# A change to a kernel

A Trainium2 kernel in Tile for eight cores. Each change is traced through the code before it is run; then its result is given, and at the end why.

## The inputs

From the reference program:

~~~python
D_MODEL = 1024
BATCH = 1
SEQ = 1024
DEPTH = 1
GLA_HEADS = 4
GLA_HEAD_K = 64
GLA_HEAD_V = 128
GLA_DK = GLA_HEADS * GLA_HEAD_K
GLA_DV = GLA_HEADS * GLA_HEAD_V
GLA_GATE_RANK = 16
GLA_GATE_TAU = 16.0
GLA_CHUNK = 64
GLA_NORM_EPS = 1e-5
RWKV_HEADS = 8
RWKV_HEAD = 64
RWKV_DIM = RWKV_HEADS * RWKV_HEAD
RWKV_DECAY_RANK = 64
RWKV_ICLR_RANK = 64
RWKV_GATE_RANK = 128
RWKV_GN_EPS = 64e-5
ATT_HEADS = 8
ATT_HEAD = 64
ATT_DIM = ATT_HEADS * ATT_HEAD
DILATED_PATTERNS = ((128, 1), (512, 4), (2048, 16))
ATT_BLOCK = 128
N_BRANCH = 3
FFN_HIDDEN = -(-8 * D_MODEL // (3 * 256)) * 256
LN_EPS = 1e-5
DEEPNORM_ALPHA = (2 * DEPTH) ** 0.25
DEEPNORM_BETA = (8 * DEPTH) ** -0.25
GLA_WIDTHS = (GLA_DK, GLA_DK, GLA_DV, GLA_GATE_RANK, GLA_DV)
RWKV_WIDTHS = (RWKV_DIM, RWKV_DIM, RWKV_DIM, RWKV_DECAY_RANK, RWKV_ICLR_RANK, RWKV_GATE_RANK)
ATT_WIDTHS = (ATT_DIM, ATT_DIM, ATT_DIM)
RWKV_IN = sum(RWKV_WIDTHS)
D_IN = sum(GROUP_WIDTHS)
_first_inputs = setup_float32
~~~

The reference program's inputs, by name, type and shape, before any split over the cores:

~~~text
x: bfloat16 [1, 1024, 1024]
c: bfloat16 [1, 1024]
w_ada: bfloat16 [1, 1024, 6144]
b_ada: bfloat16 [1, 6144]
w_in: bfloat16 [1, 1024, 7952]
gla_w_alpha: bfloat16 [1, 16, 256]
gla_b_alpha: bfloat16 [1, 256]
gla_norm_g: bfloat16 [1, 128]
rwkv_mu: bfloat16 [1, 1792]
rwkv_w0: bfloat16 [1, 512]
rwkv_w_up: bfloat16 [1, 64, 512]
rwkv_a0: bfloat16 [1, 512]
rwkv_a_up: bfloat16 [1, 64, 512]
rwkv_g_up: bfloat16 [1, 128, 512]
rwkv_k_k: bfloat16 [1, 512]
rwkv_k_a: bfloat16 [1, 512]
rwkv_r_k: bfloat16 [1, 8, 64]
rwkv_gn_g: bfloat16 [1, 512]
rwkv_gn_b: bfloat16 [1, 512]
w_branch: bfloat16 [1, 3, 512, 1024]
w_out: bfloat16 [1, 1024, 1024]
ln1_g: bfloat16 [1, 1024]
ln1_b: bfloat16 [1, 1024]
ffn_w1: bfloat16 [1, 1024, 5632]
ffn_w2: bfloat16 [1, 2816, 1024]
ln2_g: bfloat16 [1, 1024]
ln2_b: bfloat16 [1, 1024]
~~~

## The kernel

This version passes the check below. Parts that the changes do not touch are left out, as marked.

~~~python
import numpy as np
import ml_dtypes
import concourse.bass as bass
import concourse.tile as tile
from concourse import mybir
from concourse.libnrt import PhysicalAddress, get_dma_mask_from_physical, logical_to_physical_core_id
DEBUG = False
DBGN = []
BF = mybir.dt.bfloat16
F32 = mybir.dt.float32
ALU = mybir.AluOpType
ACT = mybir.ActivationFunctionType
AX = mybir.AxisListType
ET = mybir.EngineType
GROUPS = [list(range(8))]
ALPHA = 2.0 ** 0.25
C0 = float(np.exp(-0.5))
HEAD8 = ("core_a", "core_b", "hbm")
PAIR4 = ("core_a", "core_b")
R0 = 1552
A0 = 3344
G0 = 4880
def input_shard_spec():
    return {
        "gla_w_alpha": (None, None, PAIR4),
        "gla_b_alpha": (None, PAIR4),
        "rwkv_w0": (None, HEAD8),
        "rwkv_w_up": (None, None, HEAD8),
# ... lines 29 to 36 left out
def _bf(a):
    return np.asarray(a, np.float32).astype(ml_dtypes.bfloat16)
def _host_consts():
# ... lines 40 to 43 left out
    X = same & (j < i)
    I = same & (j <= i)
    L = same & (j > i)
# ... lines 47 to 65 left out
    def logn(dist):
        n = ((dist >= 0) & (dist <= 128)).astype(np.float32)
        n += (dist >= 0) & (dist <= 512) & (dist % 4 == 0)
        n += (dist >= 0) & (dist % 16 == 0)
        return np.where(n > 0, np.log(np.maximum(n, 1)), -30000.0)
    a = p[:, None]
    b = p[None, :]
    ms = np.concatenate([logn(128 * d + a - b) for d in range(7, -1, -1)], 1)
    am = ms
    t = np.arange(1024)
    al = np.stack(
        [np.stack([2.0 ** -(h + 1) * (t // 128) * 128, 2.0 ** -(h + 1) * (t % 128)]) for h in range(8)]
    )
    return _bf(small), _bf(am), _bf(al)
def kernel(tc, ins, outs):
    nc = tc.nc
    DBGN.clear()
    ins = {n: a[tuple(slice(None) for _ in a.shape)] for n, a in ins.items()}
    V, S, P, T = nc.vector, nc.scalar, nc.gpsimd, nc.tensor
    def dbg(name, ap):
        if DEBUG:
            d = nc.dram_tensor("dbg_" + name, list(ap.shape), ap.dtype, kind="Internal")
            nc.sync.dma_start(out=d[tuple(slice(None) for _ in ap.shape)], in_=ap)
            DBGN.append("dbg_" + name)
    small_np, am_np, al_np = _host_consts()
    small_d = nc.inline_tensor(small_np, "c_small")
    am_d = nc.inline_tensor(am_np, "c_am")
    al_d = nc.inline_tensor(al_np, "c_al")
    pid = nc.sync.partition_id()
    pidv = nc.vector.partition_id()
    wi = ins["w_in"][0].rearrange("(k p) n -> p k n", p=128)
    def mm(out, lhsT, rhs, start=True, stop=True):
        T.matmul(out, lhsT, rhs, start=start, stop=stop)
    from contextlib import ExitStack
    es = ExitStack()
    with es:
        cp = es.enter_context(tc.sbuf_pool(name="cp", bufs=1))
# ... lines 103 to 107 left out
        def pm(shape, dt=F32, tag="m", name="pm"):
            return ps.tile(shape, dt, tag=tag, bufs={"m": 1, "r": 2, "s": 2, "a": 2, "g": 1}[tag], name=name)
        KB = 1024
        def bt(off_kb, shape, name, dt=BF):
            return big.tile(shape, dt, offset=int(off_kb * KB), name=name)
        c2 = cp.tile([128, 8], BF, name="c2")
        nc.scalar.dma_start(out=c2[:], in_=ins["c"][0].rearrange("(k p) -> p k", p=128))
        csm = cp.tile([128, 384 + 512 + 256 + 384 + 64], BF, name="csm")
# ... lines 116 to 123 left out
        i64 = csm[:, 1536:1600]
        wav = ins["w_ada"][0].rearrange("(k p) n -> p k n", p=128)
        wada1 = bt(0, [128, 8, 256], "wada1")
        brow1 = cp.tile([1, 256], BF, name="brow1")
        brow2 = cp.tile([1, 512], BF, name="brow2")
        wada2 = bt(86, [128, 8, 512], "wada2")
        xb = bt(12, [128, 8, 1024], "xb")
        xv = ins["x"][0].rearrange("(t p) d -> p t d", p=128)
        wraw = bt(28, [128, 8, 192], "wraw")
        wO = bt(31, [128, 8, 320], "wO")
        wL = bt(42, [128, 8, 128], "wL")
        wQK = bt(44, [128, 8, 128], "wQK")
        wga = cp.tile([128, 8, 16], BF, name="wga")
        walpha = cp.tile([16, 64], BF, name="walpha")
        balpha = cp.tile([1, 64], BF, name="balpha")
        mub = cp.tile([128, 192], BF, name="mub")
        mucb = cp.tile([128, 2], BF, name="mucb")
        blk = cp.tile([128, 128], BF, name="blk")
        P.memset(blk[:], 0.0)
        wa0 = cp.tile([1, 128], BF, name="wa0")
        ln8 = cp.tile([8, 2, 128], BF, name="ln8")
        gup = cp.tile([128, 512], BF, name="gup")
        am = cp.tile([128, 1024], BF, name="am")
        QT = mix.tile([66, 1024], BF, name="QT")
        KT = mix.tile([66, 1024], BF, name="KT")
        P.memset(QT[64:66, :], 1.0)
        xo = row.tile([128, 1024], BF, name="xo")
        def bcast(src, n, name, pool=cp, eng=None):
            t_ = pool.tile([128, n], BF, name=name)
            (eng or nc.sync).dma_start(out=t_[:], in_=src.partition_broadcast(128))
            return t_
        ones = cp.tile([1, 128], BF, name="ones")
        P.memset(ones[:], 1.0)
        onec = cp.tile([128, 1], BF, name="onec")
        P.memset(onec[:], 1.0)
        nhalf = cp.tile([128, 8], F32, name="nhalf")
        P.memset(nhalf[:], -0.5)
        modm1 = cp.tile([128, 2], F32, name="modm1")
        cth = cp.tile([128, 8], F32, name="cth")
        S.activation(cth[:], c2[:], ACT.Tanh, scale=0.5)
        ct2 = cp.tile([128, 8], F32, name="ct2")
        V.scalar_tensor_tensor(out=ct2[:], in0=cth[:], scalar=1.0, in1=c2[:], op0=ALU.add, op1=ALU.mult)
        cT = cp.tile([128, 8], BF, name="cT")
        V.tensor_scalar(cT[:], ct2[:], 0.5, None, ALU.mult)
        def modpart(w, brow, n, out):
            pmod = pm([128, 8], name="pmod", tag="g")
            for b in range(n):
                for k in range(8):
                    mm(pmod[:, b:b + 1], w[:, k, 128 * b:128 * b + 128], cT[:, k:k + 1], start=(k == 0), stop=False)
                mm(pmod[:, b:b + 1], brow[:, 128 * b:128 * b + 128], ones[:, 0:1], start=False, stop=True)
            V.tensor_copy(out=out, in_=pmod[:, 0:n])
        def allgather(dst, src, pat, stream):
            with tc.collective(replica_groups=GROUPS, shared_outs=[dst], sems=1, stream=stream) as cc:
                (recv,) = cc.sems
                n = cc.remote_dma_broadcast_einops(dst, src, remote_sem=recv, repeat=pat)
                cc.wait_inc(recv, n, acquire=[dst])
        def alltoall(dst, src, stream):
            with tc.collective(replica_groups=GROUPS, shared_outs=[dst], sems=1, stream=stream) as cc:
                (recv,) = cc.sems
                n = cc.remote_dma_broadcast_einops(dst, src, remote_sem=recv, rearrange="R P S F -> S P R F")
                cc.wait_inc(recv, n, acquire=[dst])
        sy = nc.sync
        hp = pid // 2
        with tc.manual_schedule(engines={ET.SP}):
            sy.dma_start(out=wada1[:], in_=wav[:, :, bass.ds(pid * 256, 256)])
            sy.dma_start(out=brow1[:], in_=ins["b_ada"][:, bass.ds(pid * 256, 256)])
            sy.dma_start(out=xo[:], in_=ins["x"][0, bass.ds(pid * 128, 128), :])
            modpart(wada1, brow1, 2, modm1[:])
            for q in range(2):
                sy.dma_start(out=xb[:, 2 * q:2 * q + 2, :], in_=xv[:, 2 * q:2 * q + 2, :])
            V.tensor_copy(out=wL[0:1, 0, 0:1], in_=modm1[0:1, 0:1])
            sy.dma_start(out=wL[:], in_=wi[:, :, R0 + 1536:R0 + 1664])
            for q in range(3):
                sy.dma_start(out=wraw[:, :, 64 * q:64 * q + 64], in_=wi[:, :, bass.ds(pid * 64 + (R0 + 512 * q), 64)])
            for q in range(3):
                sy.dma_start(
                    out=mub[:, 64 * q:64 * q + 64],
                    in_=ins["rwkv_mu"][0, bass.ds(pid * 64 + 512 * q, 64)].partition_broadcast(128),
                )
            sy.dma_start(out=mucb[:, 0:1], in_=ins["rwkv_mu"][0, 1536:1664].rearrange("(p o) -> p o", o=1))
            sy.dma_start(out=mucb[:, 1:2], in_=ins["rwkv_mu"][0, 1664:1792].rearrange("(p o) -> p o", o=1))
            for q in range(2, 4):
                sy.dma_start(out=xb[:, 2 * q:2 * q + 2, :], in_=xv[:, 2 * q:2 * q + 2, :])
            sy.dma_start(out=csm[:, 128:1600], in_=small_d[:, 128:1600])
            sy.dma_start(out=blk[0:64, 0:64], in_=ins["rwkv_w_up"][0])
            sy.dma_start(out=blk[64:128, 64:128], in_=ins["rwkv_a_up"][0])
            sy.dma_start(out=wa0[:, 0:64], in_=ins["rwkv_w0"])
            sy.dma_start(out=wa0[:, 64:128], in_=ins["rwkv_a0"])
            kkb = bcast(ins["rwkv_k_k"][0], 64, "kkb")
            kab = bcast(ins["rwkv_k_a"][0], 64, "kab")
            rkb = bcast(ins["rwkv_r_k"][0, 0], 64, "rkb")
            gngb = bcast(ins["rwkv_gn_g"][0], 64, "gngb")
            gnbb = bcast(ins["rwkv_gn_b"][0], 64, "gnbb")
            sy.dma_start(out=wga[:], in_=wi[:, :, 1024:1040])
            sy.dma_start(out=walpha[:], in_=ins["gla_w_alpha"][0])
            sy.dma_start(out=balpha[:], in_=ins["gla_b_alpha"])
            sy.dma_start(out=wO[:, :, 64:128], in_=wi[:, :, bass.ds(pid * 64 + 512, 64)])
            sy.dma_start(out=wO[:, :, 128:192], in_=wi[:, :, bass.ds(pid * 64 + (A0 + 1024), 64)])
            sy.dma_start(out=wO[:, :, 192:256], in_=wi[:, :, bass.ds(hp * 64, 64)])
            sy.dma_start(out=wO[:, :, 256:320], in_=wi[:, :, bass.ds(hp * 64 + 256, 64)])
            sy.dma_start(out=wQK[:, :, 0:64], in_=wi[:, :, bass.ds(pid * 64 + A0, 64)])
            sy.dma_start(out=wQK[:, :, 64:128], in_=wi[:, :, bass.ds(pid * 64 + (A0 + 512), 64)])
            sy.dma_start(out=am[:], in_=am_d[:, :])
            sy.dma_start(out=KT[64:66, :], in_=al_d[bass.ds(pid, 1), :, :].rearrange("o r t -> (o r) t"))
            sy.dma_start(out=wada2[:], in_=wav[:, :, bass.ds(pid * 512 + 2048, 512)])
            sy.dma_start(out=brow2[:], in_=ins["b_ada"][:, bass.ds(pid * 512 + 2048, 512)])
            wglo = bt(102, [128, 8, 128], "wglo")
            sy.dma_start(out=wglo[:], in_=wi[:, :, R0 + 1664:R0 + 1792])
            sy.dma_start(out=gup[:], in_=ins["rwkv_g_up"][0])
            ngb = bcast(ins["gla_norm_g"][0], 128, "ngb")
            sy.dma_start(out=ln8[:, 0, :], in_=ins["ln1_g"][0].rearrange("(k p) -> k p", p=128))
            sy.dma_start(out=ln8[:, 1, :], in_=ins["ln1_b"][0].rearrange("(k p) -> k p", p=128))
            wgt = bt(94, [128, 8, 448], "wgt")
            for n in range(3):
                sy.dma_start(out=wgt[:, :, 128 * n:128 * n + 128], in_=wi[:, :, bass.ds(pid * 128 + (G0 + 1024 * n), 128)])
            sy.dma_start(out=wgt[:, :, 384:448], in_=wi[:, :, bass.ds(pid * 64 + 1040, 64)])
            wbr = bt(46, [128, 12, 1024], "wbr")
            for n in range(3):
                sy.dma_start(out=wbr[:, 4 * n:4 * n + 4, :], in_=ins["w_branch"][0, n].rearrange("(k p) d -> p k d", p=128))
            wo = bt(70, [128, 8, 1024], "wo")
            wov = ins["w_out"][0].rearrange("(k p) d -> p k d", p=128)
            for i_ in range(2):
                sy.dma_start(out=wo[:, 4 * i_:4 * i_ + 4, :], in_=wov[:, 4 * i_:4 * i_ + 4, :])
        def rsqrt(out, in_, n):
            P.tensor_tensor(out=out, in0=in_, in1=nhalf[:, 0:n], op=ALU.pow)
        mod1 = cp.tile([128, 8, 2], F32, name="mod1")
        allgather(mod1[:], modm1[:], "R p f -> S p R f", "mod1")
        mod1f = mod1[:].rearrange("p a b -> p (a b)")
        sh1 = mod1f[:, 0:8]
        sc1p = cp.tile([128, 8], F32, name="sc1p")
        uT = bt(104, [128, 8, 1026], "uT")
        P.memset(uT[:, :, 0:1], 0.0)
        uo = row.tile([128, 8, 130], BF, name="uo")
        plown = cp.tile([128, 128], BF, name="plown")
        def own_raw():
            px = pm([128, 8, 128], BF, tag="a", name="pxo")
            for k in range(8):
                T.transpose(px[:, k, :], xo[:, 128 * k:128 * k + 128], ident)
            V.tensor_copy(out=uo[:, :, 1:129], in_=px[:])
        def own_mod():
            for k in range(8):
                us = uo[:, k, 1:129]
                if k % 2 == 0:
                    V.tensor_scalar(us, us, sc1p[:, k:k + 1], sh1[:, k:k + 1], ALU.mult, ALU.add)
                else:
                    S.activation(us, us, ACT.Identity, bias=sh1[:, k:k + 1], scale=sc1p[:, k:k + 1])
            pl = pm([128, 128], name="pl", tag="m")
            for k in range(8):
                mm(pl[:], wL[:, k, :], uo[:, k, 1:129], start=(k == 0), stop=(k == 7))
            return pl
        def make_u(h):
            for t in range(4 * h, 4 * h + 4):
                px = pm([128, 8, 128], BF, tag="r" if t % 4 < 2 else "s", name="px")
                for k in range(8):
                    T.transpose(px[:, k, :], xb[:, t, 128 * k:128 * k + 128], ident)
                if t % 2 == 0:
                    V.tensor_copy(out=uT[:, :, 1 + 128 * t:129 + 128 * t], in_=px[:])
                else:
                    S.copy(uT[:, :, 1 + 128 * t:129 + 128 * t], px[:])
            if h == 0:
                V.tensor_scalar(sc1p[:], mod1f[:, 8:16], 1.0, None, ALU.add)
                pl = own_mod()
            for k in range(8):
                us = uT[:, k, 1 + 512 * h:513 + 512 * h]
                if k % 3 < 2:
                    V.tensor_scalar(us, us, sc1p[:, k:k + 1], sh1[:, k:k + 1], ALU.mult, ALU.add)
                else:
                    S.activation(us, us, ACT.Identity, bias=sh1[:, k:k + 1], scale=sc1p[:, k:k + 1])
            if h == 0:
                S.copy(plown[:], pl[:])
        def b4(ap):
            return ap.unsqueeze(1).to_broadcast([128, 4, ap.shape[-1]])
        me_off = {"_": 0}
        def me(shape, name, dt=BF, bufs=2):
            if name not in me_off:
                n = int(np.prod(shape[1:])) * (2 if dt == BF else 4)
                me_off[name] = me_off["_"]
                me_off["_"] += -(-n // 32) * 32 * bufs
                assert me_off["_"] <= 46 * KB
            return big.tile(shape, dt, name="me_" + name, tag="me_" + name, bufs=bufs, offset=me_off[name])
        def mt(shape, name, dt=BF, bufs=2):
            return mix.tile(shape, dt, name=name, bufs=bufs)
        EO = (slice(0, 64), slice(64, 128))
        yo = me([128, 8, 64], "yo", bufs=1)
        Ms = me([128, 9, 64], "Ms", bufs=1)
        pL = mix.tile([128, 1026], BF, name="pL")
        P.memset(pL[:, 0:1], 0.0)
        laT = mix.tile([128, 1024], BF, name="laT")
        ptr = mix.tile([128, 8, 192], BF, name="ptr")
        pto = mix.tile([128, 8, 320], BF, name="pto")
        pmu = bt(36, [128, 8, 192], "pmu")
        def lora():
            lt = mix.tile([128, 1024], BF, name="lt")
            V.tensor_scalar(lt[:], pL[:, 1:1025], muc[:, 2:3], None, ALU.mult)
            V.scalar_tensor_tensor(out=laT[:], in0=pL[:, 0:1024], scalar=muc[:, 0:1], in1=lt[:], op0=ALU.mult, op1=ALU.add)
            S.activation(laT[0:64, :], laT[0:64, :], ACT.Tanh)
        def comp():
            pga = pm([16, 1024], BF, name="pga", tag="g")
            for k in range(8):
                T.transpose(pga[:, 128 * k:128 * k + 128], wga[:, k, :], ident)
            wgaT = cp.tile([16, 1024], BF, name="wgaT")
            V.tensor_copy(out=wgaT[:], in_=pga[:])
            pz = pm([128, 8, 64], name="pz", tag="g")
            for k in range(8):
                mm(pz[:, k, :], wgaT[:, 128 * k:128 * k + 128], walpha[:])
            V.tensor_copy(out=wO[:, :, 0:64], in_=pz[:])
        def rkv(h):
            pps = []
            for t in (4 * h, 4 * h + 2):
                pp = pm([128, 2, 192], name="pp", tag="a")
                pps.append((t, pp))
                for i_ in range(2):
                    for k in range(8):
                        mm(pp[:, i_, :], uT[:, k, 1 + 128 * (t + i_):129 + 128 * (t + i_)], wraw[:, k, :], start=(k == 0), stop=(k == 7))
            pras = []
            for t, pp in pps:
                V.tensor_tensor(out=pmu[:, t:t + 2, :], in0=pp[:], in1=mub[:].unsqueeze(1).to_broadcast([128, 2, 192]), op=ALU.mult)
                pra = mix.tile([128, 2, 192], BF, name="pra", bufs=2)
                S.copy(pra[:], pp[:])
                pras.append(pra)
            for (t, _), pra in zip(pps, pras):
                p2 = pm([128, 2, 192], name="pp2", tag="m")
                for i_ in range(2):
                    mm(p2[:, i_, :], shm, pmu[:, t + i_, :], start=True, stop=(t + i_ == 0))
                    if t + i_:
                        mm(p2[:, i_, :], cor, pmu[:, t + i_ - 1, :], start=False, stop=True)
                V.tensor_tensor(out=ptr[:, t:t + 2, :], in0=p2[:], in1=pra[:], op=ALU.add)
        RW = []
        def prep(h):
# ... lines 353 to 391 left out
            def b2(ap):
                return ap.unsqueeze(2).to_broadcast([128, 4, 2, 64])
            RA = mt([128, 4, 4, 64], "RA")
            V.tensor_tensor(out=RA[:, :, 0:3:2, :], in0=b2(kkn[:]), in1=b2(ex[:, 0]), op=ALU.mult)
            V.tensor_tensor(out=RA[:, :, 1, :], in0=r, in1=ex[:, 1], op=ALU.mult)
            BK = mt([128, 4, 2, 64], "BK")
# ... lines 398 to 414 left out
            GB = mt([128, 4, 2, 64], "GB")
# ... lines 416 to 420 left out
            GK = mt([128, 4, 2, 64], "GK")
            V.tensor_tensor(out=GK[:], in0=gK[:].rearrange("p t (a b) -> p t a b", a=2), in1=mK.unsqueeze(1).to_broadcast([128, 4, 2, 64]), op=ALU.mult)
            BH = mt([128, 4, 2, 64], "BH")
# ... lines 424 to 428 left out
            G = mt([128, 4], "G", F32)
# ... lines 430 to 433 left out
        def bonus(h):
            d_ = RW[h]
            rkp = mt([128, 4, 64], "rkp", bufs=1)
            P.tensor_tensor(out=rkp[:], in0=d_["r"], in1=d_["bk"][:, :, 1, :], op=ALU.mult)
            P.tensor_tensor(out=rkp[:], in0=rkp[:], in1=b4(rkb[:]), op=ALU.mult)
            bon = mt([128, 4], "bon", F32)
            V.tensor_reduce(bon[:], rkp[:], AX.X, ALU.add)
            bv = mt([128, 4, 64], "bv")
            P.tensor_tensor(out=bv[:], in0=d_["v"], in1=bon[:].unsqueeze(2).to_broadcast([128, 4, 64]), op=ALU.mult)
            P.tensor_tensor(out=bv[:], in0=bv[:], in1=b4(gnbb[:]), op=ALU.add)
            d_["bv"] = bv
        def inverse(h):
            d_ = RW[h]
            GB = d_["GB"]
            LT = me([128, 6, 4, 64], "LT", bufs=2)
            V.tensor_tensor(out=LT[:, 0], in0=GB[:, :, 0, :], in1=b4(lvl[:, 0, :]), op=ALU.mult)
            XD = me([128, 2, 4, 64], "XD", bufs=4)
# ... lines 451 to 461 left out
            )
            pa = pm([128, 4, 64], name="pa", tag="rs"[h])
            for t in range(4):
                for e in range(2):
                    mm(pa[EO[e], t, :], d_["GK"][EO[e], t, 1, :], d_["vc"][EO[e], t, :])
            S.copy(d_["RA"][:, :, 3, :], pa[:])
            for s in range(1, 6):
                pzz = pm([128, 4, 64], name="pzz", tag="rs"[h])
                for t in range(4):
                    for e in range(2):
                        mm(pzz[EO[e], t, :], LT[EO[e], s, t, :], XD[EO[e], 1, t, :])
                Z = me([128, 4, 64], "Z", bufs=2)
                S.copy(Z[:], pzz[:])
                n_ = 2 if s < 5 else 1
                pXD = pm([128, 2, 4, 64], name="pXD", tag="rs"[h])
                for t in range(4):
                    for e in range(2):
                        mm(pXD[EO[e], 0, t, :], Z[EO[e], t, :], XD[EO[e], 0, t, :])
                        if n_ == 2:
                            mm(pXD[EO[e], 1, t, :], XD[EO[e], 0, t, :], Z[EO[e], t, :])
                XDn = me([128, 2, 4, 64], "XD", bufs=4)
                V.tensor_tensor(out=XDn[:, 0:n_], in0=pXD[:, 0:n_], in1=XD[:, 0:n_], op=ALU.add)
                XD = XDn
            X = XD[:, 0]
            d_["X"] = X
        def trans(h):
            d_ = RW[h]
            X, RA, GB, BH = d_["X"], d_["RA"], d_["GB"], d_["BH"]
            pw = pm([128, 4, 128], name="pw", tag="rs"[h])
            for t in range(4):
                for e in range(2):
                    mm(pw[EO[e], t, :], X[EO[e], t, :], RA[EO[e], t, 2:4, :])
            WU = me([128, 4, 2, 64], "WU", bufs=2)
            S.copy(WU[:], pw[:].rearrange("p t (a b) -> p t a b", a=2))
            pP = pm([128, 4, 64], name="pP", tag="rs"[h])
            for t in range(4):
                for e in range(2):
                    mm(pP[EO[e], t, :], WU[EO[e], t, 0, :], BH[EO[e], t, 0, :])
            PT = me([128, 4, 64], "PT", bufs=2)
            V.tensor_tensor(out=PT[:], in0=pP[:], in1=d_["dg"][:], op=ALU.add)
            d_.update(WU=WU, PT=PT)
        def chain(h):
            d_ = RW[h]
            WU, PT, GB, GK, BH, v, RA = (d_[n] for n in ("WU", "PT", "GB", "GK", "BH", "vc", "RA"))
            for t in range(4):
                for e in range(2):
                    c_ = 8 * h + 2 * t + e
                    if c_ == 15:
                        continue
                    o = EO[1 - e]
                    st = pm([128, 64], name="st", tag="rs"[h])
                    mm(st[o, :], BH[EO[e], t, 0, :], WU[EO[e], t, 1, :], start=True, stop=False)
                    mm(st[o, :], BH[EO[e], t, 1, :], v[EO[e], t, :], start=False, stop=(c_ == 0))
                    if c_ > 0:
                        mm(st[o, :], PT[EO[e], t, :], Ms[EO[e], c_ // 2, :], start=False, stop=True)
                    V.tensor_copy(out=Ms[o, (c_ + 1) // 2, :], in_=st[o, :])
            pF = pm([128, 4, 64], name="pF", tag="rs"[h])
            for t in range(4):
                for e in range(2):
                    mm(pF[EO[e], t, :], WU[EO[e], t, 0, :], GB[EO[e], t, 1, :], start=True, stop=False)
                    mm(pF[EO[e], t, :], RA[EO[e], t, 1, :], i64[EO[e]], start=False, stop=True)
            FT = me([128, 4, 64], "FT", bufs=2)
            S.copy(FT[:], pF[:])
            py = pm([128, 4, 64], name="py", tag="rs"[h])
            for t in range(4):
                for e in range(2):
                    c_ = 8 * h + 2 * t + e
                    mm(py[EO[e], t, :], GB[EO[e], t, 1, :], WU[EO[e], t, 1, :], start=True, stop=False)
                    mm(py[EO[e], t, :], GK[EO[e], t, 0, :], v[EO[e], t, :], start=False, stop=(c_ == 0))
                    if c_ > 0:
                        mm(py[EO[e], t, :], FT[EO[e], t, :], Ms[EO[e], c_ // 2, :], start=False, stop=True)
            ysq = me([128, 4, 64], "ysq", F32, bufs=1)
            S.activation(ysq[:], py[:], ACT.Square)
            ve = mt([128, 4], "ve", F32)
            V.tensor_reduce(ve[:], ysq[:], AX.X, ALU.add)
            V.tensor_scalar(ve[:], ve[:], 1.0 / 64, 64e-5, ALU.mult, ALU.add)
            rst = mt([128, 4], "rst", F32)
            rsqrt(rst[:], ve[:], 4)
            yv = me([128, 4, 64], "yv", BF, bufs=2)
            V.tensor_tensor(out=yv[:], in0=py[:], in1=rst[:].unsqueeze(2).to_broadcast([128, 4, 64]), op=ALU.mult)
            V.tensor_tensor(out=yv[:], in0=yv[:], in1=b4(gngb[:]), op=ALU.mult)
            V.tensor_tensor(out=yo[:, 4 * h:4 * h + 4, :], in0=yv[:], in1=d_["bv"][:], op=ALU.add)
        modm2 = cp.tile([128, 4], F32, name="modm2")
        modpart(wada2, brow2, 4, modm2[:])
        mod2 = cp.tile([128, 8, 4], F32, name="mod2")
        allgather(mod2[:], modm2[:], "R p f -> S p R f", "mod2")
        mod2f = mod2[:].rearrange("p a b -> p (a b)")
        def rt(shape, name, dt=BF):
            return row.tile(shape, dt, name=name)
        muc = cp.tile([128, 4], F32, name="muc")
        V.tensor_copy(out=muc[:, 0:2], in_=mucb[:])
        V.tensor_scalar(muc[:, 2:4], mucb[:], -1.0, 1.0, ALU.mult, ALU.add)
        kabn = cp.tile([128, 64], BF, name="kabn")
        V.tensor_scalar(kabn[:], kab[:], -1.0, None, ALU.mult)
        with tc.manual_schedule(engines={ET.PE, ET.DVE, ET.Activation}):
            own_raw()
            make_u(0)
            allgather(pL[:, 1:1025].rearrange("p (r f) -> p r f", r=8), plown[:], "R p f -> S p R f", "lora")
            rkv(0)
            lora()
            make_u(1)
            rkv(1)
        dbg("uT", uT[:, :, 0:1025])
        comp()
        for h in range(2):
            RW.append(prep(h))
            inverse(h)
            trans(h)
        dbg("ptr", ptr[:])
        chain_done = []
        bonus(0)
        chain(0)
        bonus(1)
        chain(1)
        dbg("yo", yo[:])
        ryt = rt([128, 8, 64], "ryt")
        alltoall(ryt[:], yo[:], "rwkv")
        V.tensor_scalar(wO[:, :, 192:256], wO[:, :, 192:256], 0.125, None, ALU.mult)
        V.tensor_scalar(wQK[:, :, 0:64], wQK[:, :, 0:64], 0.125, None, ALU.mult)
        for t in range(8):
            po_ = pm([128, 320], name="pp_o", tag="a" if t % 3 else "m")
            for k in range(8):
                mm(po_[:], uT[:, k, 1 + 128 * t:129 + 128 * t], wO[:, k, :], start=(k == 0), stop=False)
            mm(po_[:, 0:64], ones[:], balpha[:], start=False, stop=True)
            (S.copy if t % 2 else V.tensor_copy)(pto[:, t, :], po_[:])
        dbg("pto", pto[:])
        for h in range(2):
            pq = pm([128, 512], name="pq", tag="a")
            for k in range(8):
                mm(pq[:], wQK[:, k, :], uT[:, k, 1 + 512 * h:513 + 512 * h], start=(k == 0), stop=(k == 7))
            S.copy(QT[0:64, 512 * h:512 * h + 512], pq[0:64, :])
            V.tensor_copy(out=KT[0:64, 512 * h:512 * h + 512], in_=pq[64:128, :])
        V.tensor_copy(out=uo[:, :, 0:1], in_=uT[:, :, bass.ds(pidv * 128, 1)])
        dbg("mod1", mod1f)
        dbg("mod2", mod2f)
        go = me([128, 8, 64], "go", bufs=1)
        Ss = me([128, 9, 64], "Ss", bufs=1)
        na = me([128, 8, 64], "na", F32, bufs=1)
        z = pto[:, :, 0:64]
        V.scalar_tensor_tensor(out=na[:], in0=z, scalar=-1.0, in1=z, op0=ALU.mult, op1=ALU.min)
        S.activation(na[:], na[:], ACT.Exp)
        S.activation(na[:], na[:], ACT.Ln, bias=1.0)
        lga = me([128, 8, 64], "lga", bufs=1)
        V.scalar_tensor_tensor(out=lga[:], in0=z, scalar=0.0, in1=na[:], op0=ALU.min, op1=ALU.subtract)
        for h in range(2):
            hs = slice(4 * h, 4 * h + 4)
            gv, gq, gk = pto[:, hs, 64:128], pto[:, hs, 192:256], pto[:, hs, 256:320]
            lg = lga[:, hs, :]
            ge = me([128, 3, 4, 64], "ge", bufs=1)
            lgf = lg.rearrange("p a b -> p (a b)")
            pe = pm([128, 2, 256], name="pe2", tag="r")
            mm(pe[:, 0, :], tri[:, 1, :], lgf)
            mm(pe[:, 1, :], tri[:, 2, :], lgf)
            S.activation(ge[:, 0:2].rearrange("p a b c -> p a (b c)"), pe[:], ACT.Exp, scale=1.0 / 16)
            S.activation(ge[:, 2].rearrange("p b c -> p (b c)"), pe[:, 0, :], ACT.Exp, scale=-1.0 / 16)
            pg = pm([128, 8], name="pg2", tag="r")
            for t in range(4):
                for e in range(2):
                    mm(pg[EO[e], t:t + 1], lg[EO[e], t, :], onec[EO[e], :])
            Gg = mt([128, 4], "Gg", F32)
            S.activation(Gg[:], pg[:, 0:4], ACT.Exp, scale=1.0 / 16)
            dgg = me([128, 4, 64], "dgg", bufs=2)
            P.tensor_tensor(out=dgg[:], in0=b4(i64), in1=Gg[:].unsqueeze(2).to_broadcast([128, 4, 64]), op=ALU.mult)
            qk = me([128, 4, 2, 2, 64], "qk", bufs=1)
            def w2_(ap):
                return ap.unsqueeze(2).to_broadcast([128, 4, 2, 64])
            V.tensor_tensor(out=qk[:, :, 0], in0=w2_(gq), in1=w2_(ge[:, 0]), op=ALU.mult)
            V.tensor_tensor(out=qk[:, :, 1], in0=w2_(gk), in1=w2_(ge[:, 2]), op=ALU.mult)
            kh = me([128, 4, 64], "kh", bufs=2)
            P.tensor_tensor(out=kh[:], in0=gk, in1=ge[:, 1], op=ALU.mult)
            ptr_ = pm([128, 2, 512], BF, name="ptr_", tag="r")
            for t in range(4):
                for w in range(2):
                    T.transpose(ptr_[:, w, 128 * t:128 * t + 128], qk[:, t, w].rearrange("p a b -> p (a b)"), ident)
            qkT = me([128, 2, 512], "qkT", bufs=1)
            V.tensor_copy(out=qkT[:], in_=ptr_[:])
            pat = pm([128, 4, 64], name="pat", tag="r")
            aT = me([128, 4, 64], "aT", bufs=2)
            for t in range(4):
                for e in range(2):
                    sl = slice(128 * t + 64 * e, 128 * t + 64 * e + 64)
                    mm(pat[EO[e], t, :], qkT[EO[e], 1, sl], qkT[EO[e], 0, sl])
            V.tensor_tensor(out=aT[:], in0=pat[:], in1=b4(mB[:, 1, :]), op=ALU.mult)
            for t in range(4):
                for e in range(2):
                    c_ = 8 * h + 2 * t + e
# ... lines 648 to 670 left out
        P.tensor_copy(out=Va[:, :, 0:64], in_=pto[:, :, 128:192])
        for qh in range(2):
            pO = pm([128, 4, 66], name="pO", tag="m")
            for qb in range(4 * qh, 4 * qh + 4):
# ... lines 675 to 679 left out
                for b in range(nb):
                    w = min(512, n - 512 * b)
                    mo = 128 * (7 - qb) + 512 * b
                    pS = pm([128, 512], name="pS", tag="a")
                    mm(pS[:, 0:w], QT[:, qs], KT[:, 512 * b:512 * b + w])
                    V.tensor_tensor_reduce(
                        out=sm[:, 512 * b:512 * b + w], in0=pS[:, 0:w], in1=am[:, mo:mo + w], scale=1.0,
                        scalar=-1e30 if b == 0 else m2[:, 0:1], op0=ALU.add, op1=ALU.max, accum_out=m2[:, b:b + 1],
                    )
# ... lines 689 to 713 left out
        alltoall(rat[:], ao[:], "att")
        gsend = bt(86, [128, 8, 448], "gsend")
        for t in range(8):
            pgt = pm([128, 448], name="pgt", tag="s" if t in (3, 5, 7) else "g")
            for k in range(8):
                mm(pgt[:], uT[:, k, 1 + 128 * t:129 + 128 * t], wgt[:, k, :], start=(k == 0), stop=(k == 7))
            S.activation(gsend[:, t, :], pgt[:], ACT.Tanh, scale=0.5)
            V.scalar_tensor_tensor(out=gsend[:, t, 384:448], in0=gsend[:, t, 384:448], scalar=1.0, in1=pgt[:, 384:448], op0=ALU.add, op1=ALU.mult)
# ... lines 722 to 724 left out
        for k in range(8):
            mm(pgl[:, 0:129], wglo[:, k, :], uo[:, k, 0:129], start=(k == 0), stop=(k == 7))
        glp = rt([128, 130], "glp", F32)
        S.copy(glp[:, 0:129], pgl[:, 0:129])
# ... lines 729 to 734 left out
        pgu = pm([128, 512], name="pgu", tag="g")
        mm(pgu[:], sgl[:], gup[:])
        gT = rt([128, 512], "gT")
        V.tensor_copy(out=gT[:], in_=pgu[:])
        V.tensor_scalar(ngb[:], ngb[:], 0.5, None, ALU.mult)
        og = rt([128, 4, 128], "og")
        V.tensor_tensor(
            out=og[:].rearrange("p a (h c) -> p a h c", h=2),
            in0=gt[:, :, 384:448].rearrange("p (a h) c -> p a h c", h=2),
            in1=ngb[:].rearrange("p (h c) -> p h c", h=2).unsqueeze(1).to_broadcast([128, 4, 2, 64]),
            op=ALU.mult,
        )
        modb = cp.tile([128, 32], BF, name="modb")
        V.tensor_copy(out=modb[:], in_=mod2f)
        pln = pm([128, 16], BF, name="pln", tag="g")
        for a in range(2):
            T.transpose(pln[:, 8 * a:8 * a + 8], ln8[:, a, :], ident[0:8, 0:8])
        lnT = cp.tile([128, 16], F32, name="lnT")
        V.tensor_copy(out=lnT[:], in_=pln[:])
        s2p = cp.tile([128, 8], F32, name="s2p")
        V.tensor_scalar(s2p[:], mod2f[:, 16:24], 1.0, None, ALU.add)
        a2 = cp.tile([128, 8], F32, name="a2")
        V.tensor_tensor(out=a2[:], in0=lnT[:, 0:8], in1=s2p[:], op=ALU.mult)
        b2 = cp.tile([128, 8], F32, name="b2")
        V.tensor_tensor(out=b2[:], in0=lnT[:, 8:16], in1=s2p[:], op=ALU.mult)
        V.tensor_tensor(out=b2[:], in0=b2[:], in1=mod2f[:, 8:16], op=ALU.add)
        paced = []
        def load(out, in_):
            d_ = nc.sync.dma_start(out=out, in_=in_)
            if len(paced) >= 3:
                tc.add_manual_dep(
                    d_.ins, paced[-3].ins.name,
                    mybir.DependencyInfo(mybir.DependencyClass.Sync, mybir.DependencyReason.DATA), reason="paced loads",
                )
            paced.append(d_)
        mixs.close()
        late = es.enter_context(tc.sbuf_pool(name="late", bufs=1, reuse_waits="tile"))
        def lo(off, shape, name, dt=BF):
            return big.tile(shape, dt, name=name, offset=(104 + off) * KB)
        def lt_(shape, name, dt=BF):
            return late.tile(shape, dt, name=name)
        lnb = [None] * 4
        def lnload(q):
            nm = ("ln1_g", "ln1_b", "ln2_g", "ln2_b")[q]
            o_ = (116, 118, 102, None)[q]
            lnb[q] = bt(o_, [128, 1024], nm) if o_ else lt_([128, 1024], nm)
            load(lnb[q][:], ins[nm][0].partition_broadcast(128))
        w1 = []
        w1v = ins["ffn_w1"][0].rearrange("(k p) (g n) -> p k g n", p=128, g=2)
        for j, off in enumerate((86, 0, 16, None, None, 32)):
            w = 512 if j < 5 else 256
            t_ = bt(off, [128, 8, 2, w], f"w1_{j}") if off is not None else lt_([128, 8, 2, w], f"w1_{j}")
            for g in range(2):
                for i_ in range(2):
                    load(t_[:, 4 * i_:4 * i_ + 4, g, :], w1v[:, 4 * i_:4 * i_ + 4, g, 512 * j:512 * j + w])
            w1.append(t_)
            if j == 1:
                lnload(0)
                lnload(1)
        w2v = ins["ffn_w2"][0].rearrange("(k p) d -> p k d", p=128)
        w2a = bt(46, [128, 10, 1024], "w2a")
        w2b = bt(66, [128, 10, 1024], "w2b")
        w2c = bt(40, [128, 2, 1024], "w2c")
        for i_ in range(5):
            load(w2a[:, 2 * i_:2 * i_ + 2, :], w2v[:, 2 * i_:2 * i_ + 2, :])
        for i_ in range(5):
            load(w2b[:, 2 * i_:2 * i_ + 2, :], w2v[:, 10 + 2 * i_:12 + 2 * i_, :])
        load(w2c[:], w2v[:, 20:22, :])
        lnload(2)
        lnload(3)
        def w2s(kt):
            return w2a[:, kt, :] if kt < 10 else (w2b[:, kt - 10, :] if kt < 20 else w2c[:, kt - 20, :])
# ... lines 807 to 816 left out
        for n in (0, 1, 2):
# ... lines 818 to 821 left out
            for b in range(2):
                pj = pm([128, 512], name="pj", tag="s")
                for q in range(4):
                    mm(pj[:], oT[:, 4 * n + q, :], wbr[:, 4 * n + q, 512 * b:512 * b + 512], start=(q == 0), stop=(q == 3))
                V.scalar_tensor_tensor(
                    out=sn[:, n, 512 * b:512 * b + 512].rearrange("p (a c) -> p a c", a=4), in0=gt[:, 4 * b:4 * b + 4, 128 * n:128 * n + 128],
# ... lines 828 to 840 left out
        for b in range(2):
            pmT = pm([128, 4, 128], name="pmT", tag="r")
            for q in range(4):
                d0 = 128 * (4 * b + q)
                for i_, n in enumerate((0, 1, 2)):
                    mm(pmT[:, q, :], sn[:, n, d0:d0 + 128], ident, start=(i_ == 0), stop=(i_ == 2))
            S.activation(mT[:, 4 * b:4 * b + 4, :], pmT[:], ACT.Copy, scale=0.5)
        xr = lt_([128, 1024], "xr", F32)
        def ln_stats(src, nm):
            s6 = lt_([128, 2, 6], nm + "s6", F32)
            mv = lt_([128, 2], nm + "mv", F32)
            for b in range(2):
                V.bn_stats(s6[:, b, :], src[:, 512 * b:512 * b + 512])
            V.bn_aggr(mv[:], s6[:])
            ve = lt_([128, 1], nm + "ve", F32)
            V.tensor_scalar(ve[:], mv[:, 1:2], 1e-5, None, ALU.add)
            rs = lt_([128, 1], nm + "rs", F32)
            rsqrt(rs[:], ve[:], 1)
            return mv, rs
        for b in range(2):
            bs = slice(512 * b, 512 * b + 512)
            ph = pm([128, 512], name="ph", tag="s")
            for k in range(8):
                mm(ph[:], mT[:, k, :], wo[:, k, bs], start=(k == 0), stop=(k == 7))
            V.tensor_tensor(out=xr[:, bs], in0=ph[:], in1=gp[0][:, bs], op=ALU.mult)
            V.scalar_tensor_tensor(out=xr[:, bs], in0=xo[:, bs], scalar=ALPHA, in1=xr[:, bs], op0=ALU.mult, op1=ALU.add)
# ... lines 867 to 878 left out
        P.tensor_tensor(out=x1[:], in0=xn[:], in1=lnb[0][:], op=ALU.mult)
        P.tensor_tensor(out=x1[:], in0=x1[:], in1=lnb[1][:], op=ALU.add)
        dbg("x1", x1[:])
        hT = lo(4, [128, 22, 128], "hT")
        for j in range(6):
            nt = 4 if j < 5 else 2
            pgu_ = [pm([128, 4, 128], name=f"pgu{g}", tag="r" if g == 0 else "a") for g in range(2)]
            for g in range(2):
                for i_ in range(nt):
                    for k in range(8):
                        mm(pgu_[g][:, i_, :], w1[j][:, k, g, 128 * i_:128 * i_ + 128], u2T[:, k, :], start=(k == 0), stop=(k == 7))
            sg = big.tile([128, 4, 128], BF, name="sg", tag="sg", bufs=2, offset=114 * KB)
            S.activation(sg[:, 0:nt, :], pgu_[0][:, 0:nt, :], ACT.Silu)
            V.tensor_tensor(out=hT[:, 4 * j:4 * j + nt, :], in0=pgu_[1][:, 0:nt, :], in1=sg[:, 0:nt, :], op=ALU.mult)
        CH = ((0, 512, "s"), (512, 384, "s"), (896, 128, "m"))
        yps = [pm([128, w], name=f"yps{o_}", tag=tg) for o_, w, tg in CH]
        every = bt(0, [128, 8, 1024], "every")
        P.memset(every[:], 0.0)
        xr2 = xr
        s62 = lt_([128, 8, 6], "s62", F32)
        with tc.manual_schedule(engines={ET.PE}):
            for (o_, w, _), y_ in zip(CH, yps):
                for kt in range(22):
# ... lines 902 to 915 left out
        HV = (slice(0, 256), slice(256, 512), slice(512, 1024))
        for hv in HV:
            V.scalar_tensor_tensor(out=xr2[:, hv], in0=xr2[:, hv], scalar=mv2[:, 0:1], in1=lnb[2][:, hv], op0=ALU.subtract, op1=ALU.mult)
            V.scalar_tensor_tensor(out=yf[:, hv], in0=xr2[:, hv], scalar=rs2[:], in1=lnb[3][:, hv], op0=ALU.mult, op1=ALU.add)
        with tc.collective(replica_groups=GROUPS, shared_outs=[every[:]], sems=3, stream="out") as cc:
            for arm in tc.SwitchCoreId([ET.Pool], n=256):
                rank = arm.logical % 8
                phys = [logical_to_physical_core_id(arm.logical - rank + r_, arm.node_id_4, trn_type="TRN2") for r_ in range(8)]
                masks = [get_dma_mask_from_physical(p_, phys[0]) for p_ in phys]
                to = PhysicalAddress.from_phys(phys[0])
                for b in range(3):
                    cc.remote_dma(
                        every[:, rank, HV[b]], yf[:, HV[b]], remote_sem=cc.sems[b],
                        pid=to.pnc, routing_id=to.rid, dma_engine_mask=masks[rank],
                    )
                if rank == 0:
# ... lines 932 to 937 left out
~~~

## The check

Each version is built for the chip and then run in the instruction-level simulator with its race detector on. The run must end, and the outputs must be finite and agree with the reference within bounds. A version can fail by a data race, a semaphore race, a deadlock, NaN or inf, wrong values, a read of memory that it has not written, or a refusal by the build. The simulator fills memory that was never written with NaN and refuses most reads of bytes that still belong to an earlier tile. Tile gives a tile its slot at its first write; tiles of one tag take their slots in the order in which the code first writes them, while other ready work may be reordered; a deadlock over slots is found when the kernel is built. The race detector takes semaphore waits and drains, with what follows from them, as order. Queue order serves between TensorE's matmuls and transposes, except in the row-tile case below; on another engine it does not order a compute instruction's write after an earlier compute instruction's read, whatever the distance. It also counts as data races, when nothing orders them, two engines on one PSUM bank and 32-partition quadrant, reads included; two matmuls from different row tiles of one tiling mode into one bank and quadrant; and two Pool instructions in which different Q7 cores both read or both write the same 16 partitions, the cores being counted from each operand's start partition. A wait on an engine's compute instruction covers its earlier compute instructions. Most reads of SBUF or PSUM bytes last written under another tensor's name are refused, padding included.

## Change 1, to the kernel above

~~~diff
--- before.py
+++ after.py
@@ -214,36 +214,6 @@
             rkb = bcast(ins["rwkv_r_k"][0, 0], 64, "rkb")
             gngb = bcast(ins["rwkv_gn_g"][0], 64, "gngb")
             gnbb = bcast(ins["rwkv_gn_b"][0], 64, "gnbb")
-            sy.dma_start(out=wga[:], in_=wi[:, :, 1024:1040])
-            sy.dma_start(out=walpha[:], in_=ins["gla_w_alpha"][0])
-            sy.dma_start(out=balpha[:], in_=ins["gla_b_alpha"])
-            sy.dma_start(out=wO[:, :, 64:128], in_=wi[:, :, bass.ds(pid * 64 + 512, 64)])
-            sy.dma_start(out=wO[:, :, 128:192], in_=wi[:, :, bass.ds(pid * 64 + (A0 + 1024), 64)])
-            sy.dma_start(out=wO[:, :, 192:256], in_=wi[:, :, bass.ds(hp * 64, 64)])
-            sy.dma_start(out=wO[:, :, 256:320], in_=wi[:, :, bass.ds(hp * 64 + 256, 64)])
-            sy.dma_start(out=wQK[:, :, 0:64], in_=wi[:, :, bass.ds(pid * 64 + A0, 64)])
-            sy.dma_start(out=wQK[:, :, 64:128], in_=wi[:, :, bass.ds(pid * 64 + (A0 + 512), 64)])
-            sy.dma_start(out=am[:], in_=am_d[:, :])
-            sy.dma_start(out=KT[64:66, :], in_=al_d[bass.ds(pid, 1), :, :].rearrange("o r t -> (o r) t"))
-            sy.dma_start(out=wada2[:], in_=wav[:, :, bass.ds(pid * 512 + 2048, 512)])
-            sy.dma_start(out=brow2[:], in_=ins["b_ada"][:, bass.ds(pid * 512 + 2048, 512)])
-            wglo = bt(102, [128, 8, 128], "wglo")
-            sy.dma_start(out=wglo[:], in_=wi[:, :, R0 + 1664:R0 + 1792])
-            sy.dma_start(out=gup[:], in_=ins["rwkv_g_up"][0])
-            ngb = bcast(ins["gla_norm_g"][0], 128, "ngb")
-            sy.dma_start(out=ln8[:, 0, :], in_=ins["ln1_g"][0].rearrange("(k p) -> k p", p=128))
-            sy.dma_start(out=ln8[:, 1, :], in_=ins["ln1_b"][0].rearrange("(k p) -> k p", p=128))
-            wgt = bt(94, [128, 8, 448], "wgt")
-            for n in range(3):
-                sy.dma_start(out=wgt[:, :, 128 * n:128 * n + 128], in_=wi[:, :, bass.ds(pid * 128 + (G0 + 1024 * n), 128)])
-            sy.dma_start(out=wgt[:, :, 384:448], in_=wi[:, :, bass.ds(pid * 64 + 1040, 64)])
-            wbr = bt(46, [128, 12, 1024], "wbr")
-            for n in range(3):
-                sy.dma_start(out=wbr[:, 4 * n:4 * n + 4, :], in_=ins["w_branch"][0, n].rearrange("(k p) d -> p k d", p=128))
-            wo = bt(70, [128, 8, 1024], "wo")
-            wov = ins["w_out"][0].rearrange("(k p) d -> p k d", p=128)
-            for i_ in range(2):
-                sy.dma_start(out=wo[:, 4 * i_:4 * i_ + 4, :], in_=wov[:, 4 * i_:4 * i_ + 4, :])
         def rsqrt(out, in_, n):
             P.tensor_tensor(out=out, in0=in_, in1=nhalf[:, 0:n], op=ALU.pow)
         mod1 = cp.tile([128, 8, 2], F32, name="mod1")
@@ -553,10 +523,44 @@
         V.tensor_scalar(muc[:, 2:4], mucb[:], -1.0, 1.0, ALU.mult, ALU.add)
         kabn = cp.tile([128, 64], BF, name="kabn")
         V.tensor_scalar(kabn[:], kab[:], -1.0, None, ALU.mult)
+        P.memset(pL[:, 0:1], 0.0)
         with tc.manual_schedule(engines={ET.PE, ET.DVE, ET.Activation}):
             own_raw()
             make_u(0)
-            allgather(pL[:, 1:1025].rearrange("p (r f) -> p r f", r=8), plown[:], "R p f -> S p R f", "lora")
+        allgather(pL[:, 1:1025].rearrange("p (r f) -> p r f", r=8), plown[:], "R p f -> S p R f", "lora")
+        P.tensor_copy(out=wga[0:1, 0, 0:1], in_=pL[0:1, 1:2])
+        with tc.manual_schedule(engines={ET.SP}):
+            sy.dma_start(out=wga[:], in_=wi[:, :, 1024:1040])
+            sy.dma_start(out=walpha[:], in_=ins["gla_w_alpha"][0])
+            sy.dma_start(out=balpha[:], in_=ins["gla_b_alpha"])
+            sy.dma_start(out=wO[:, :, 64:128], in_=wi[:, :, bass.ds(pid * 64 + 512, 64)])
+            sy.dma_start(out=wO[:, :, 128:192], in_=wi[:, :, bass.ds(pid * 64 + (A0 + 1024), 64)])
+            sy.dma_start(out=wO[:, :, 192:256], in_=wi[:, :, bass.ds(hp * 64, 64)])
+            sy.dma_start(out=wO[:, :, 256:320], in_=wi[:, :, bass.ds(hp * 64 + 256, 64)])
+            sy.dma_start(out=wQK[:, :, 0:64], in_=wi[:, :, bass.ds(pid * 64 + A0, 64)])
+            sy.dma_start(out=wQK[:, :, 64:128], in_=wi[:, :, bass.ds(pid * 64 + (A0 + 512), 64)])
+            sy.dma_start(out=am[:], in_=am_d[:, :])
+            sy.dma_start(out=KT[64:66, :], in_=al_d[bass.ds(pid, 1), :, :].rearrange("o r t -> (o r) t"))
+            sy.dma_start(out=wada2[:], in_=wav[:, :, bass.ds(pid * 512 + 2048, 512)])
+            sy.dma_start(out=brow2[:], in_=ins["b_ada"][:, bass.ds(pid * 512 + 2048, 512)])
+            wglo = bt(102, [128, 8, 128], "wglo")
+            sy.dma_start(out=wglo[:], in_=wi[:, :, R0 + 1664:R0 + 1792])
+            sy.dma_start(out=gup[:], in_=ins["rwkv_g_up"][0])
+            ngb = bcast(ins["gla_norm_g"][0], 128, "ngb")
+            sy.dma_start(out=ln8[:, 0, :], in_=ins["ln1_g"][0].rearrange("(k p) -> k p", p=128))
+            sy.dma_start(out=ln8[:, 1, :], in_=ins["ln1_b"][0].rearrange("(k p) -> k p", p=128))
+            wgt = bt(94, [128, 8, 448], "wgt")
+            for n in range(3):
+                sy.dma_start(out=wgt[:, :, 128 * n:128 * n + 128], in_=wi[:, :, bass.ds(pid * 128 + (G0 + 1024 * n), 128)])
+            sy.dma_start(out=wgt[:, :, 384:448], in_=wi[:, :, bass.ds(pid * 64 + 1040, 64)])
+            wbr = bt(46, [128, 12, 1024], "wbr")
+            for n in range(3):
+                sy.dma_start(out=wbr[:, 4 * n:4 * n + 4, :], in_=ins["w_branch"][0, n].rearrange("(k p) d -> p k d", p=128))
+            wo = bt(70, [128, 8, 1024], "wo")
+            wov = ins["w_out"][0].rearrange("(k p) d -> p k d", p=128)
+            for i_ in range(2):
+                sy.dma_start(out=wo[:, 4 * i_:4 * i_ + 4, :], in_=wov[:, 4 * i_:4 * i_ + 4, :])
+        with tc.manual_schedule(engines={ET.PE, ET.DVE, ET.Activation}):
             rkv(0)
             lora()
             make_u(1)
~~~

### Trace

1. The hunks, in order.
 - Hunk 1 removes thirty lines from the first SP block: the loads of `wga`, `walpha`, `balpha`, `wO`, `wQK`, `am`, `KT[64:66]`, `wada2`, `brow2`, `wglo`, `gup`, `ngb`, `ln8`, `wgt`, `wbr` and `wo`.
 - Hunk 2a adds a second `P.memset(pL[:, 0:1], 0.0)`.
 - Hunk 2b closes the PE/DVE/Activation manual block after `make_u(0)`, so the "lora" allgather stands outside it.
 - Hunk 2c adds `P.tensor_copy(out=wga[0:1, 0, 0:1], in_=pL[0:1, 1:2])`.
 - Hunk 2d puts the thirty lines in a new SP block after that copy and opens a second manual block at `rkv(0)`.

2. `pL` memset. The earlier `P.memset(pL[:, 0:1], 0.0)` stays where `pL` is created, and the new one rewrites column 0 with the same value on Pool. The allgather writes columns 1 to 1024, and `lora()` reads `pL[:, 0:1024]` later in the text, so Tile orders it after both. Nothing is lost here.

3. The gating copy. Is it legal? It is one bf16 element, SBUF to SBUF, on Pool; the Trainium skill bars Pool only from PSUM. Source column 1 of partition 0 is written by the allgather, whose `cc.wait_inc(recv, n, acquire=[dst])` covers `pL`. The output is one element of `wga`, and the following DMA rewrites all of `wga`. That is a write after a write on a tracked tile, so the DMA waits for the copy. SP is scheduled in written order, so the loads behind it issue later as well. The allgather needs `plown`, which comes from `own_mod`, `wL`, `uo` and `mod1`. `wL`, `xo` and `xb` are loaded in the first SP block and `mod1` comes from `modm1` over `wada1`. None of these waits on a moved load, so the gate closes no cycle through them.

4. Each moved name, first read against the new write position (just before `rkv(0)`).
 - `wga`, `walpha`, `wO[:, :, 0:64]`: `comp()` is called after `rkv(1)`. Later than the load.
 - `balpha`, `wO`, `wQK`: the two `V.tensor_scalar` scalings by 0.125 and the `po_` and `pq` loops, later.
 - `KT`, `am`: attention, later. `gup`, `wglo`, `ngb`, `ln8`, `wgt`, `wbr`, `wo`: gates and output stages, later. The Python names `wglo`, `ngb`, `wgt`, `wbr`, `wo`, `wov` are bound in the same function body before their uses.
 - `wada2`, `brow2`: the use is `modpart(wada2, brow2, 4, modm2[:])`. It stands directly after `modm2 = cp.tile([128, 4], F32, name="modm2")`, ahead of `muc`, `kabn`, hunk 2a and the new SP block. This read precedes its load.

5. Does anything else write `wada2` or `brow2` first? Their creations are `wada2 = bt(86, [128, 8, 512], "wada2")` and `brow2 = cp.tile([1, 512], BF, name="brow2")`, which only name tiles. The sole printed writers are the two `sy.dma_start` lines now moved. The passing version had them in the first SP block, ahead of `modpart`; the new one does not.

6. Run `modpart` by hand. With n = 4, trip b = 0, k = 0 reads `w[:, 0, 0:128]` as the stationary operand. A middle trip, b = 2, k = 4, reads `w[:, 4, 256:384]`. Trip b = 3, k = 7 reads `w[:, 7, 384:512]`, then `brow[:, 384:512]`. All 8192 bytes per partition of `wada2` (86 to 94 KiB) and all 1024 bytes of `brow2` are read.

7. Could reordering rescue it? Tile derives dependencies from the traced order. In that order the matmul reads come before the DMAs, so the edge is a write after a read: the DMA waits for the matmul, and no edge makes the matmul wait for data. Any schedule that respects that edge leaves the matmul with bytes nobody wrote. `gsend` also uses 86 KiB, but it is written far later.

8. How does it show? The tiles have no write before the read, hence no slot from a first write at that point; the printed lines do not say whether the builder objects there. If built, the simulator meets NaN-filled bytes. The access itself is a read of never-written memory. Slot deadlock is a less likely reading.

9. Remaining place: splitting the manual block. `rkv(0)`, `lora()`, `make_u(1)`, `rkv(1)` keep their order, and their inputs `wraw`, `mub`, `csm`, `xb` remain in the first block. The parts left out of `prep` and `inverse` do not affect step 6.

10. Forecast: the read of `wada2` and `brow2` by `modpart` before their load is certain on every schedule and ranks first; NaN in the outputs would be its consequence. The failure is expected as a read of unwritten memory.

Verdict before the run: it reads memory that it has not written, or goes out of bounds (chance of passing: 3 in 100).

### Result

The version read memory that it had not written, or went out of bounds.

~~~text
concourse.bass_interp.WorkerFailure: Worker process crashed during simulation: 2 (exit code 1), 3 (exit code 1), 4 (exit code 1), 6 (exit code 1), 7 (exit code 1)
Worker 2 raised RuntimeError: Attempt to read data for sbuf tensor wada2_120 (id: 11) accessed memory that's uninitialized
(The other workers' errors are in this exception's `raised`, and on stderr.)
~~~

## Trying a fix

Steps 4 to 6 found this fault. Worker 2's `wada2_120` (id: 11) is the tile `wada2` that `modpart(wada2, brow2, 4, modm2[:])` reads before its moved load. `brow2` has the same slip. Both loads have to precede that call, so only these two moves are undone.

~~~diff
--- before.py
+++ after.py
@@ -215,4 +215,6 @@
             gngb = bcast(ins["rwkv_gn_g"][0], 64, "gngb")
             gnbb = bcast(ins["rwkv_gn_b"][0], 64, "gnbb")
+            sy.dma_start(out=wada2[:], in_=wav[:, :, bass.ds(pid * 512 + 2048, 512)])
+            sy.dma_start(out=brow2[:], in_=ins["b_ada"][:, bass.ds(pid * 512 + 2048, 512)])
         def rsqrt(out, in_, n):
             P.tensor_tensor(out=out, in0=in_, in1=nhalf[:, 0:n], op=ALU.pow)
@@ -542,6 +544,4 @@
             sy.dma_start(out=am[:], in_=am_d[:, :])
             sy.dma_start(out=KT[64:66, :], in_=al_d[bass.ds(pid, 1), :, :].rearrange("o r t -> (o r) t"))
-            sy.dma_start(out=wada2[:], in_=wav[:, :, bass.ds(pid * 512 + 2048, 512)])
-            sy.dma_start(out=brow2[:], in_=ins["b_ada"][:, bass.ds(pid * 512 + 2048, 512)])
             wglo = bt(102, [128, 8, 128], "wglo")
             sy.dma_start(out=wglo[:], in_=wi[:, :, R0 + 1664:R0 + 1792])
~~~

`modpart` again reads two tiles written earlier in the text, as in the passing kernel, while the other 28 moved lines stay behind the gate. No space is added: `wada2` keeps 86 to 94 KiB, which no other early tile overlaps. Every other moved tile is first read after `rkv(0)`. The remaining risk is a fault that the crash hid, in the gate's order against the "lora" gather or in the split manual block; it looks small. Chance of passing: 84 in 100.

The patched version passed the check.

The run confirms that the patched version passes, though not on a chip. The patch cures the fault: `modpart` now waits for data loaded before it, and no other order is added. It gives up the gating of the `wada2` and `brow2` loads; 28 of the thirty moved lines stay behind the gate. The other place to mend is the reader: `modpart` and the "mod2" allgather could move below the new SP block.

## Why change 1 failed

Tile draws its dependencies in the order in which the code is traced. A load that stands after its reader is ordered behind the reads, so no edge makes the matmuls wait for data. The check's text lists a read of unwritten memory as a failure, and the message reports one on `wada2`; that dependencies follow the traced order is how Tile works and is not in either.

Before the change, the two loads in the first SP block preceded `modpart`.

A chip would be harmed too (not run): the matmuls would consume whatever bytes lie there, and `modm2` feeds `mod2` and later `a2` and `b2`, so the results would be wrong.

The trace in hindsight. The forecast was right. Steps 4 to 7 decided it, and they hold. Step 6 recounts correctly: 8 × 512 bf16 elements are 8192 bytes per partition, from 86 to 94 KiB, and `brow2` holds 1024 bytes. The moved lines count to thirty. Step 8 left open whether the builder would object first; the result settles that it built and that the simulator stopped at the read. The patched version passed with the gate and the split manual block kept, as steps 3 and 9 expected, and no second fault showed.

To carry over. When a block of loads is moved later in a Tile kernel, find the first reader of every moved tile and check that it still stands after the load in the traced text; a reader left above has the load ordered behind it, and becomes a read of unwritten memory where nothing else wrote those bytes of the tile earlier.
